# A change to a kernel

A Trainium2 kernel in raw Bass. Each change is traced through the code before it is run; then its result is given, and at the end why.

## The inputs

From the reference program:

~~~python
D_MODEL = 1024
BATCH = 1
SEQ = 256
DEPTH = 2
GRID_W = 64
CTX_LEN = 256
Q_BLOCK = 128
ROPE_BASE = 10000.0
EPS = 1e-6
MLA_HEADS = 8
MLA_NOPE = 64
MLA_ROPE = 32
MLA_QK = MLA_NOPE + MLA_ROPE
MLA_V = 64
MLA_Q_RANK = 384
MLA_KV_RANK = 256
GQA_HEADS = 8
GQA_KV_HEADS = 2
GQA_GROUP = GQA_HEADS // GQA_KV_HEADS
GQA_DIM = 64
FOUR_GROUPS = 4
FOUR_GROUP_DIM = 128
FOUR_WIDTH = FOUR_GROUPS * FOUR_GROUP_DIM
D_FF = 2816
CONV_W = 3
N_BRANCH = 3
KV_COLS = MLA_KV_RANK + MLA_ROPE + 2 * GQA_KV_HEADS * GQA_DIM
Q_COLS = MLA_Q_RANK + GQA_HEADS * GQA_DIM
FOUR_START = KV_COLS + Q_COLS
GATE_START = FOUR_START + FOUR_WIDTH
IN_COLS = GATE_START + N_BRANCH * D_MODEL
N_MIXERS = 3
D_HEAD = 64
ROT_DIM = D_HEAD // 4
ROPE_THETA = 500000.0
PLE_DIM = 256
RMS_EPS = 1e-6
NEG_INF = -1e30
N_NORMS = 8
A_PAIRS = ((128, 1), (512, 4), (2048, 16))
A_HEADS = 8
A_BLOCK = 64
B_HEADS = 16
B_KV_HEADS = 4
B_RADIUS = 128
B_BLOCK = 128
C_HEADS = 16
NA_ROWS = 8
NA_COLS = 16
NA_QC = 16
def setup_inputs(seed=0):
    out = dict(first_inputs(seed))
    for name, value in second_inputs(seed + 1).items():
        if name != "x":
            out[name + "_2"] = value
    return out
def setup_inputs(seed=0):
    import zlib
    import numpy as np
    out = dict(_drawn_inputs(seed))
    spreads = {}
    factors = {'g_norm1': 8.0,
     'g_norm2': 5.304,
     'g_cq': 8.0,
     'g_ckv': 8.0,
     'g_qn_mla': 8.0,
     'g_kn_mla': 8.0,
     'g_qn_gqa': 8.0,
     'g_kn_gqa': 8.0,
     'conv_b': 6.952,
     'b_sink_2': 8.0,
     'norm_g_2': 8.0}
    for name, (base, spread) in spreads.items():
        noise = np.random.default_rng([zlib.crc32(name.encode()), seed]).standard_normal(out[name].shape)
        drawn = base * np.exp(spread * noise) if base else spread * noise
        out[name] = __import__('jax').numpy.asarray(drawn.astype(out[name].dtype))
    for name, factor in factors.items():
        out[name] = (out[name] * factor).astype(out[name].dtype)
    return out
~~~

## The kernel

This version passes the check below. Parts that the changes do not touch are left out, as marked.

~~~python
from contextlib import ExitStack
import itertools
import numpy as np
import concourse.bass as bass
from concourse import mybir
F32 = mybir.dt.float32
F32R = mybir.dt.float32r
ALU = mybir.AluOpType
ACT = mybir.ActivationFunctionType
AX_X = mybir.AxisListType.X
P = 128
T = 256
NT = T // P
# ... lines 14 to 18 left out
T_COS = T // 2 + 1
# ... lines 20 to 22 left out
GQA_H, GQA_KV, DH = 8, 2, 64
FG, FD = 4, 128
# ... lines 25 to 36 left out
A_G, A_H = 3, 8
A_PAIRS = ((128, 1), (512, 4), (2048, 16))
B_H, B_KV = 16, 4
# ... lines 40 to 43 left out
SK, SN = 2, 512
TURN_LAG, VALUE_LAG = 3, 4
# ... lines 46 to 49 left out
CTX, LAT = 0, 1
# ... lines 51 to 76 left out
MOD_SLOTS, MOD_W = 4, 32
# ... lines 78 to 80 left out
    def __init__(self, kind, counts, before, l=None, s=None, which=None, splits=None, full=None, kc=None, units=None,
                 w=None, conv=None, name=None, heads=None, chunks=None, part=None, j=None, half=None, dup=None, wide=None, blocks=None, pad=None, mod=None):
# ... lines 83 to 85 left out
        self.j, self.half, self.dup, self.wide, self.blocks, self.pad, self.mod = j, half, dup, wide, blocks, pad, mod
# ... lines 87 to 94 left out
    def attend(name, heads, blocks, s, mod=None):
# ... lines 96 to 184 left out
    stages, before = [], dict.fromkeys(COUNTS, 0)
    for kind, counts, args in out:
        stages.append(Stage(kind, counts, before, **args))
        before = {k: before[k] + counts[k] for k in COUNTS}
# ... lines 189 to 193 left out
def turn_banks(st, s):
    per = st.blocks * 2 * P // SN
    return [st.tk + per * s + j for j in range(per)]
# ... lines 197 to 211 left out
    if st.kind not in ("gates", "up") or st.units < 2 * PAIRS:
# ... lines 213 to 218 left out
def rounds(st, j, i, h, ring, lead=0):
    per = len(slot_shapes(st.kc))
    return i * (PAIRS * per // ring) + ((st.n + lead + j * per + h) // ring + 1)
def over_units(eng, st, body, chain=None, steps=0):
# ... lines 223 to 240 left out
def at(x, n=1):
    return slice(x, x + n) if isinstance(x, int) else bass.ds(x, n)
def wait_count(eng, sem, value):
    if not isinstance(value, int) or value > 0:
        eng.wait_ge(sem, value)
# ... lines 246 to 253 left out
        self.eng, self.sem, self.n, self.extra = eng, sem, 0, 0
# ... lines 255 to 260 left out
def build(nc, dram, out):
    with ExitStack() as ctx:
        def sem(name):
            return ctx.enter_context(nc.semaphore(name))
# ... lines 265 to 281 left out
        rden = sb("rden", [P, 16])
# ... lines 283 to 312 left out
        sizes = [("qkv", NT * C_GATE), ("qT", MLA_H * T), ("qgT", GQA_H // 2 * T), ("gT", 24 * T), ("kT", MLA_H * 2 * T),
                 ("kgT", GQA_KV * 2 * T), ("v", 2 * NT * MLA_H * MLA_V), ("vg", 2 * NT * GQA_KV * DH)]
        o1, n1 = offsets(sizes)
        W_A, W_B = 3 * A_G * A_H * DH, (B_H + 2 * B_KV) * DH
        sizes = [("qkv", NT * W_A), ("qT", 12 * T), ("kT", 12 * T), ("sm", 4 * 513), ("mask", N_MASK + N_ORDER), ("pT", DEPTH * 2 * T)]
        o2, n2 = offsets(sizes)
        (qkv1, qT1, qgT, gT, kT1, kgT, v1, vg, oThi1, oTlo1, fThi1, fTlo1,
         qkvA, qkvB, kdupB, sgate, sgained, qT2, kT2, sm, mask, order, pT, phi, plo, oThi2, oTlo2, fThi2, fTlo2) = region(max(n1, n2), [
             ("b1_qkv", 0, [P, NT, C_GATE], F32),
             ("b1_qT", o1["qT"], [P, MLA_H, T], F32),
             ("b1_qgT", o1["qgT"], [P, GQA_H // 2, T], F32),
             ("b1_gT", o1["gT"], [P, 24, T], F32),
             ("b1_kT", o1["kT"], [P, MLA_H, 2 * T], F32),
             ("b1_kgT", o1["kgT"], [P, GQA_KV, 2 * T], F32),
             ("b1_v", o1["v"], [P, 2 * NT, MLA_H, MLA_V], F32),
             ("b1_vg", o1["vg"], [P, 2 * NT, GQA_KV, DH], F32),
# ... lines 329 to 334 left out
             ("b2_kdup", 8192, [P, NT, B_KV, 2, DH], F32),
# ... lines 336 to 354 left out
        kdup1 = sil.reshape([P, 2 * T])[:, :].rearrange("p (t k e d) -> p t k e d", t=NT, e=2, d=DH)
# ... lines 356 to 361 left out
        ident = const("ident", P)
# ... lines 363 to 370 left out
        G0 = [ctx.enter_context(nc.psum_tensor(f"G{b}", [P, SN], F32)) for b in range(2)]
        S = ctx.enter_context(nc.psum_tensor("S", [P, 4 * SN], F32))
        TB = [ctx.enter_context(nc.psum_tensor(f"TB{b}", [P, SN], F32)) for b in range(2)]
# ... lines 374 to 401 left out
        rs_ready = sem("rs_ready")
        rows_ready = sem("rows_ready")
        s_done = sem("s_done")
        max_done = sem("max_done")
        exp_done = sem("exp_done")
        latent_turned = sem("latent_turned")
# ... lines 408 to 413 stand in the diff
        gate_diag = sem("gate_diag")
        final_rows = sem("final_rows")
        conv_mid = sem("conv_mid")
        conv_done = sem("conv_done")
        silu_done = sem("silu_done")
        ffn_done = sem("ffn_done")
# ... lines 420 to 443 left out
        pair_done = sem("pair_done")
        pair_free = sem("pair_free")
# ... lines 446 to 468 left out
        mods = [st for st in STAGES if st.mod]
        mod_base = {st: sum(z.mod[2] for z in mods[:n]) for n, st in enumerate(mods)}
        def mod_source(st, i):
            l, first, count, _ = st.mod
# ... lines 473 to 487 left out
        def value_bank(st, p):
            return G0[0] if st.mod else G0[p % 2]
        def lead_steps(st, n):
            last = max(st.mod[3])
# ... lines 492 to 524 left out
        def split_weights(st, j, i, k, on_slot, which=None):
# ... lines 526 to 533 left out
        def over_chunks(eng, st, split, before, between, after, chain=None, steps=0):
# ... lines 535 to 548 left out
        def loaded(n):
            if not isinstance(n, int):
                return slice(0, SK), slice(0, SN)
# ... lines 552 to 559 left out
            return slice(0, shapes[h]), slice(0, width)
# ... lines 561 to 586 left out
        def pick(q, outs):
            srcs = [TB[q % 2][0:dst.shape[0], n * T:(n + 1) * T] for n, (dst, _, _) in enumerate(outs)]
            return [(src, dst, sc, bi) for src, (dst, sc, bi) in zip(srcs, outs)]
        def turned(st):
# ... lines 591 to 593 left out
            elif st.kind == "gqat":
                keys = slice(st.s * T, (st.s + 1) * T)
                outs = [(kgT[:, g, keys], None, None) for g in range(GQA_KV)]
                if st.full:
                    outs += [(qgT[:, c, :], None, None) for c in range(GQA_H // 2)]
            elif st.kind == "mlat" and not st.full:
                keys = slice(st.s * T, (st.s + 1) * T)
# ... lines 601 to 604 left out
        def prob_banks(st, s):
            to = probT[s // 2 % 2]
            nb, t = st.blocks, s % 2
            per = SN // P
            return [(q, [(TB[q % 2][:, :].rearrange("p (c n) -> p c n", c=per),
                          to[:, n * per:(n + 1) * per, t * P:(t + 1) * P], None, None)])
                    for n, q in enumerate(turn_banks(st, s))]
        def before(st, kind):
            return [z for z in STAGES[:STAGES.index(st)] if z.kind == kind][-1]
        def parts_of(st):
            if st.kind != "ctrans":
                return {}
            return {q: (2 * n, 2 * n + len(parts)) for n, (q, parts) in enumerate(turned(st))}
# ... lines 618 to 624 left out
        def _(sp):
# ... lines 626 to 715 left out
        def _(pe):
            def mod_unit(st, i):
                g = mod_base[st] + i
                pe.wait_ge(mod_full[g % 2], 16 * MOD_SLOTS * SK * (g // 2 + 1))
                for c in range(SK):
                    for z in range(MOD_SLOTS):
                        mm = pe.matmul(G0[1][z * MOD_W:(z + 1) * MOD_W - 2 * i, :], silz[:, z * SK + c, 2 * i:MOD_W],
                                       modw[:, g % 2 * MOD_SLOTS + z, c, :], start=i == 0 and c == 0,
                                       stop=i == st.mod[2] - 1 and c == SK - 1, skip_group_check=True)
                mm.then_inc(mod_used, 1)
            def mod_fold(st):
                pe.wait_ge(mod_copied, mods.index(st) + 1)
                n = 2 * st.mod[2]
                for q in range(SN // P):
                    mm = pe.matmul(G0[1][:, q * n:(q + 1) * n], modsum[:, q * P:(q + 1) * P], fold[:, MOD_W // 2 - n:],
                                   start=True, stop=True, skip_group_check=True)
                mm.then_inc(mod_folded, 1)
            def turn_rows(st, n):
# ... lines 734 to 737 left out
                for c in range(2):
                    c0 = (2 * n + c) * P
                    for t in range(NT):
                        mm = pe.matmul(turned_banks(st)[n][:, c * T + t * P:c * T + (t + 1) * P], resid[st.s][:, t, c0:c0 + P],
                                       diag2[:, t, :], start=True, stop=True, skip_group_check=True)
                mm.then_inc(turned_done, 2)
            def turn_sum(st):
                wait_count(pe, rows_ready, st.rr - 2 * NT)
                for t in range(NT):
                    for q in (0, 2, 1, 3):
                        mm = pe.matmul(half_turned(st, q)[:, t * P:(t + 1) * P], resid[LAT][:, t, q * P:(q + 1) * P], ident,
                                       start=t == 0 and q < 2, stop=False, is_transpose=True, skip_group_check=True)
                mm.then_inc(old_turned, 1)
                for t in range(NT):
                    pe.wait_ge(factor_diag, NT * seams.index(st) + t + 1)
                    for q in (0, 2, 1, 3):
                        mm = pe.matmul(half_turned(st, q)[:, t * P:(t + 1) * P], seam_rows(st)[:, t, q * P:(q + 1) * P], diag2[:, t, :],
                                       start=False, stop=True, skip_group_check=True)
                        if t == NT - 1 and q >= 2:
                            mm.then_inc(turned_done, 2)
            def turn_half(st, hf):
# ... lines 759 to 761 left out
                for t in range(NT):
                    pe.wait_ge(rows_ready, st.rr - 2 * NT + hf * NT + t + 1 - (hf and st in seams))
                    for q in (0, 2, 1, 3):
                        c = hf * KD // 2 + q
                        tr = pe.transpose(half_turned(st, c)[:, t * P:(t + 1) * P], resid[LAT][:, t, c * P:(c + 1) * P], ident)
                        if t == NT - 1 and q >= 2:
                            tr.then_inc(turned_done, 2)
            def turn_by_row(st):
                for b in range(2):
                    wait_count(pe, bank_free[b], st.u + 2 - PAIRS)
                for t in range(NT):
                    pe.wait_ge(diag_done, NT * st.ng + t + 1)
                    for c in range(KD):
                        mm = pe.matmul(turned_banks(st)[c // 2][:, c % 2 * T + t * P:c % 2 * T + (t + 1) * P],
                                       resid[st.s][:, t, c * P:(c + 1) * P], diag2[:, t, :], start=True, stop=True, skip_group_check=True)
                        if t == NT - 1 and c % 2:
                            mm.then_inc(turned_done, 2)
            def product(st, hi, lo, fm, inner_unit=None):
# ... lines 780 to 788 left out
                def passes(b, j, r, kc, c0, n, first, last, fresh, pieces):
                    out_ = acc(st, j, b)
                    if not fm:
                        rows_ = slice(b * P, (b + 1) * P)
                        for c in range(kc):
                            w_hi, w_lo = whi[:, r, c, 0:n], wlo[:, r, c, 0:n]
                            h_hi, h_lo = hi[:, c0 + c, rows_], lo[:, c0 + c, rows_]
                            for z, (x, w) in enumerate(((h_hi, w_hi), (h_hi, w_lo), (h_lo, w_hi))):
# ... lines 797 to 800 left out
                                mm = pe.matmul(out_[:, 0:n], x, w, start=first and c == 0 and z == 0,
                                               stop=last and c == kc - 1 and z == 2, skip_group_check=True)
                        return mm
                    for m in range(2):
                        w0 = m * (SN // 2) + b * P if st.kind == "up" else (2 * b + m) * P
                        for c in range(kc):
# ... lines 807 to 811 left out
                            for z, (w, x) in enumerate(terms):
# ... lines 813 to 817 left out
                                if (m * kc + c) * 3 + z in pieces:
                                    for cols_ in (slice(0, PIECE), slice(PIECE, T)):
                                        mm = pe.matmul(o[:, cols_], w, x[:, cols_], start=False, stop=False, skip_group_check=True)
                                    continue
                                mm = pe.matmul(o, w, x, start=first and c == 0 and m == 0 and z == 0,
                                               stop=last and c == kc - 1 and z == len(terms) - 1, skip_group_check=True)
                    return mm
                def unit(k, j, i):
# ... lines 826 to 853 left out
                    if isinstance(k, int) and k == 0 and by_residue(st):
                        pe.wait_ge(rs_ready, st.rq)
                        pe.wait_ge(ld_mask, 48)
                        for to in range(NT):
                            for t in range(NT):
                                mm = pe.matmul(TB[0][:, to:to + 1], order[:, t, to, :], rs[:, t, 1:2], start=t == 0, stop=t == NT - 1)
                        mm.then_inc(order_done, 1)
# ... lines 861 to 867 left out
            def transposes(q, blocks, parts=P):
# ... lines 869 to 871 left out
                for n, blk in enumerate(blocks):
                    tr = pe.transpose(TB[b][0:parts, n * P:(n + 1) * P], blk, ident)
                tr.then_inc(tr_done[b], 1)
            def turn_heads(st, n0, n1):
                src, w = (qkvB, 0) if st.dup else (qkvA, A_G * A_H * DH)
# ... lines 877 to 887 left out
            def attention(st):
                pairs_ = head_pairs(st)
                nb, n = st.blocks, 2 * len(pairs_)
                heads2 = before(st, "qkt") if st.name != "own" else None
                def scores(s):
                    name, c, _ = pairs_[s // 2]
                    rows_q = slice(s % 2 * P, (s % 2 + 1) * P)
                    parts = []
                    for j in range(2):
                        lo = slice(j * DH, (j + 1) * DH)
                        if name == "mla":
                            h = 2 * c + j
                            parts.append([(qT1[0:QK, h, rows_q], kT1[0:QK, h, 0:nb * P])])
                        elif name == "gqa":
                            parts.append([(qgT[lo, c, rows_q], kgT[lo, 2 * c // (GQA_H // GQA_KV), 0:nb * P])])
                        elif name == "b":
                            parts.append([(qT2[lo, c, rows_q], kT2[lo, 2 * c // (B_H // B_KV), :])])
                        else:
                            parts.append([(qT2[lo, g * A_H // 2 + c, rows_q],
                                           kT2[lo, g * A_H // 2 + c, rows_q if g else slice(0, T)]) for g in range(A_G)])
# ... lines 908 to 910 left out
                    for both in zip(*parts):
                        for j, (q, k) in enumerate(both):
                            w = k.shape[-1]
                            mm = pe.matmul(S[:, at_[j]:at_[j] + w], q, k, start=True, stop=True, skip_group_check=True)
                            at_[j] += w
                    mm.then_inc(s_done, 1)
                def turn(s):
                    blocks = [prob[:, s % 3, j, c * P:(c + 1) * P] for j in range(2) for c in range(nb)]
                    banks = turn_banks(st, s)
# ... lines 920 to 939 stand in the diff
                            if name == "mla":
                                v = v1[:, z, h, :]
                            elif name == "gqa":
                                v = vg[:, z, h // (GQA_H // GQA_KV), :]
                            elif name == "b":
                                v0 = (B_H + B_KV + h // (B_H // B_KV)) * DH
                                v = qkvB[:, z, v0:v0 + DH]
                            else:
                                v0 = (2 * A_G * A_H + max(0, z - 1) * A_H + h) * DH
                                v = qkvA[:, z if z < NT else t, v0:v0 + DH]
                            mm = pe.matmul(G[j * DH:(j + 1) * DH, rows_q], v, turned_[:, j * nb + z, rows_q],
                                           start=z == 0, stop=z == nb - 1, skip_group_check=True)
                    if t == 1:
                        mm.then_inc(pair_done, 1)
                def latent_pair(m):
                    count = 4 * latents.index(mlat) + m + 1
                    pe.wait_ge(latent_keys, count)
                    pe.wait_ge(latent_queries, count)
                branches = STAGES[STAGES.index(st) + 1]
                mlat = before(st, "mlat") if st.name == "own" else None
                wait_units(pe, bank_free, st.u)
                for s in range(n + VALUE_LAG):
                    if mlat and s < 2:
# ... lines 963 to 967 left out
                    if mlat and s == TURN_LAG:
                        latent_pair(3)
                    if heads2 and s in (2, 4):
                        ready = heads2.counts["tk"] if s == 4 else 2 if heads2.dup else 2 * A_G
                        wait_transposed(pe, tr_free, heads2.tk + ready)
                    if s < n:
                        scores(s)
                    if heads2 and s < 4:
# ... lines 976 to 981 stand in the diff
                        product(branches, oThi1, oTlo1, True, 0)
                    if s >= VALUE_LAG:
                        values(s - VALUE_LAG)
                if st.mod:
                    mod_fold(st)
            pe.wait_ge(silz_done, 2)
            for st in STAGES:
                if st.kind == "mod":
                    for i in range(st.mod[2]):
                        mod_unit(st, i)
                        if i == 1:
                            for n in range(KD // 2):
# ... lines 994 to 1021 left out
                elif st.kind == "gqat":
                    transposes(st.tk, [kdup1[:, t, g].rearrange("p e d -> p (e d)") for g in range(GQA_KV) for t in range(NT)])
# ... lines 1024 to 1027 left out
                elif st.kind == "four1":
                    for b in range(2):
                        c0 = C_F + (2 * st.part + b) * FD
                        wait_count(pe, bank_free[b], st.u + 1 - PAIRS)
                        for t in range(NT):
                            mm = pe.matmul(acc(st, 0, b)[:, 0:T], qkv1[:, t, c0:c0 + FD], dft_t[:, t, :], start=t == 0, stop=t == NT - 1)
                        mm.then_inc(extra_done[b], 1)
                elif st.kind == "four2":
                    for g in range(FG):
                        b = g % 2
                        wait_count(pe, bank_free[b], st.u + g // 2 + 1 - PAIRS)
                        pe.matmul(acc(st, g // 2, b)[:, 0:T_COS], const("cd", FD), spectrum[g][:, 0:T_COS], start=True, stop=True,
                                  skip_group_check=True)
                        pe.matmul(acc(st, g // 2, b)[:, T_COS:T], const("sd", FD), spectrum[g][:, T_COS:], start=True, stop=True,
                                  skip_group_check=True).then_inc(extra_done[b], 1)
                elif st.kind == "mlat" and st.full:
# ... lines 1044 to 1046 left out
                    for n, bank_ in enumerate(latent_banks(st)):
# ... lines 1048 to 1050 left out
                        for z, (h, t) in enumerate(itertools.product((h0, h0 + 1), range(NT))):
                            tr = pe.transpose(bank_[0:QK, z * P:(z + 1) * P], src[:, t, h * QK:(h + 1) * QK], ident)
# ... lines 1053 to 1064 left out
                elif st.kind == "br":
                    if st.part == 0 and first_branch(before(st, "attn"), MLA_H + GQA_H) is not None:
# ... lines 1067 to 1085 left out
        def _(act):
# ... lines 1087 to 1118 left out
            def evac(q, parts):
                act.wait_ge(tr_done[0], q // 2 + 1)
                for src, dst, scale, bias in parts:
                    if scale is None:
                        ins = act.copy(dst, src)
                    elif bias is None:
                        ins = act.activation(dst, src, ACT.Copy, scale=scale)
                    else:
                        ins = act.activation(dst, src, ACT.Identity, scale=scale, bias=bias)
                ins.then_inc(tr_free[0], 1)
# ... lines 1129 to 1144 left out
            act.wait_ge(mod_used, mods[0].mod[2])
            for n in range(LEAD - 1):
                hi_part(act, n, n, n // RAW + 1, n // SPLIT + 1)
            for st in STAGES:
# ... lines 1149 to 1156 left out
                for q, parts in turned(st)[:TURNED[st.dup][0] if st.kind == "qkt" else None]:
                    if q % 2 == 0:
                        evac(q, parts)
                        if st.kind == "qkt" and q == st.tk:
                            act.activation(warm[:, :], ident[:, 0:1], ACT.Exp)
# ... lines 1162 to 1202 left out
                elif st.kind == "gates":
# ... lines 1204 to 1211 left out
                    def scaled_rows(prep):
                        for t in range(NT):
                            act.wait_ge(rs_ready, prep.rq + t + 1)
                            act.copy(vg[:, prep.s * NT + t], qkv1[:, t, C_VG:C_CQ].rearrange("p (k d) -> p k d", d=DH))
                            for z, (c0, n) in enumerate(((0, KV_RANK), (C_CQ, Q_RANK))):
                                c = slice(c0, c0 + n)
# ... lines 1218 to 1247 left out
                elif st.kind == "attn":
                    if st.name == "own":
                        act.activation(warm[:, :], ident[:, 0:1], ACT.Exp)
                    pairs_ = head_pairs(st)
                    width, n = st.blocks * P, 2 * len(pairs_)
                    scale = 1.0 if st.name == "own" else DH ** -0.5
                    heads2 = before(st, "qkt") if st.name != "own" else None
# ... lines 1255 to 1272 stand in the diff
                            if s >= 3:
                                for q in turn_banks(st, s - 3):
                                    act.wait_ge(tr_done[q % 2], q // 2 + 1)
                            for j in range(2):
                                if st.name == "own":
                                    s0 = (2 * (s % 2) + j) * SN
                                    src, dst = S[:, s0:s0 + width], prob[:, s % 3, j, 0:width]
                                else:
                                    w = width + (st.name == "b")
# ... lines 1282 to 1294 stand in the diff
                            for h in [h for h, step_ in enumerate(lead_steps(st, n)) if step_ == s]:
                                act.wait_ge(mod_used, mod_base[st] + st.mod[2])
# ... lines 1297 to 1304 stand in the diff
                    act.wait_ge(extra_done[0], st.x + 1)
                    act.copy(gtB[:, 0:SN], acc(st, 0, 0)).then_inc(bank_free[0], 1)
                elif st.kind == "up" and st.conv:
                    def middle(k, j, i):
                        for b in range(2):
                            v = k * 2 + (st.v + b)
# ... lines 1311 to 1340 left out
                elif st.kind == "qkv":
                    rows_out = qkvA if st.w[0] == "a_wqkv_2" else qkvB
# ... lines 1343 to 1378 left out
                elif st.kind == "wo1":
                    def half_squares(k, b):
                        act.wait_ge(half_ready, 4 * wo1s.index(st) + 2 * k + b + 1)
                        c = slice(k * SN, (k + 1) * SN)
# ... lines 1383 to 1402 left out
        def _(dve):
# ... lines 1404 to 1425 left out
            def evac(q, parts):
                dve.wait_ge(tr_done[1], q // 2 + 1)
                for src, dst, scale, bias in parts:
                    if scale is None:
                        ins = dve.tensor_copy(dst, src)
                    elif bias is None:
                        ins = dve.tensor_scalar(dst, src, scale, None, ALU.mult)
                    else:
                        ins = dve.tensor_scalar(dst, src, scale, bias, ALU.mult, ALU.add)
                ins.then_inc(tr_free[1], 1)
# ... lines 1436 to 1438 left out
            def over_heads(ap, h):
                return ap.unsqueeze(1).to_broadcast([P, h, ap.shape[-1]])
            def per_head(ap, d):
                return ap.unsqueeze(2).to_broadcast([P, ap.shape[-1], d])
            def gate_matrix(st):
                g = modT[:, st.l, st.part * KD:(st.part + 1) * KD, st.s].unsqueeze(2).to_broadcast([P, KD, P])
                dve.tensor_tensor(diag[st.part].rearrange("p (k n) -> p k n", k=KD), over_heads(ident, KD), g, ALU.mult)\
# ... lines 1446 to 1451 left out
            def rope(src, dst, tab, t, h, tmpa, tmpb):
                cos, sin, half = rope_tab[tab]
                n = h * 2 * half
                def both(a):
                    return a[:, t * half:(t + 1) * half].unsqueeze(1).unsqueeze(1).to_broadcast([P, h, 2, half])
                x4 = src.rearrange("p h (e d) -> p h e d", e=2)
                a4, b4 = (z[:, 0:n].rearrange("p (h e d) -> p h e d", e=2, h=h) for z in (tmpa, tmpb))
                step(dve.tensor_tensor(a4, x4, both(cos), ALU.mult))
                link(dve.tensor_tensor(b4, x4, both(sin), ALU.mult))
# ... lines 1461 to 1467 left out
            def prep_rows(st):
# ... lines 1469 to 1471 left out
                for t in range(NT):
# ... lines 1473 to 1480 left out
                    head_squares(q1[:, t, C_KG:C_VG], GQA_KV, DH, ms[:, t, 2:4], scratch)
                    w = 4
                    if st.full:
                        head_squares(q1[:, t, C_QG:C_F], GQA_H, DH, ms[:, t, 4:12], scratch)
# ... lines 1485 to 1494 left out
                for t in range(NT):
                    dve.wait_ge(rs_ready, st.rq + t + 1)
                    if st not in shared:
                        link(dve.tensor_copy(vg[:, st.s * NT + t], q1[:, t, C_VG:C_CQ].rearrange("p (k d) -> p k d", d=DH)))
# ... lines 1499 to 1503 left out
                    groups = [(C_KG, GQA_KV, 2, "kg")] + ([(C_QG, GQA_H, 4, "qg")] if st.full else [])
                    for c0, h, m, gain in groups:
                        x3 = q1[:, t, c0:c0 + h * DH].rearrange("p (h d) -> p h d", h=h)
# ... lines 1507 to 1590 left out
            def half_row(post, t, hf):
                st = STAGES[STAGES.index(post) - 1]
                dve.wait_ge(bank_free[t], st.u + hf + 1)
                c = slice(hf * SN, (hf + 1) * SN)
                y, x = sgained if post.j == 7 else ybuf, resid[LAT][:, t, c]
                dve.scalar_tensor_tensor(x, y[:, t, c], rs[:, t, 0:1], x, ALU.mult, ALU.add).then_inc(rows_ready, 1)
            def factor(post, t):
                dve.wait_ge(rs_ready, post.rq + t + 1)
                dve.tensor_scalar(diag2[:, t, :], ident, rs[:, t, 0:1], None, ALU.mult).then_inc(factor_diag, 1)
# ... lines 1600 to 1607 left out
            def row_diag(st, t):
                dve.wait_ge(rs_ready, st.rq + t + 1)
                dve.tensor_scalar(diag2[:, t, :], ident, rs[:, t, 0:1], None, ALU.mult).then_inc(diag_done, 1)
# ... lines 1611 to 1623 left out
            sinks = rows[:, ROWS["sink"]:ROWS["sink"] + B_H]
            link(dve.tensor_scalar(sinks, sinks, float(DH) ** 0.5, None, ALU.mult))
            for l in range(DEPTH):
                for name, d in (("qn", QK), ("qg", DH)):
# ... lines 1628 to 1630 left out
            link(dve.tensor_reduce(fold, ident.rearrange("p (z c) -> p c z", c=MOD_W)[:, MOD_W // 2:, :], AX_X, ALU.add))
            def mod_copy(st):
                dve.wait_ge(mod_used, mod_base[st] + st.mod[2])
# ... lines 1634 to 1636 left out
            def mod_columns(st, free):
                l, first, count, _ = st.mod
# ... lines 1639 to 1642 left out
                bias = col(f"bmod{l}", first * per, count * per).rearrange("p (i q) -> p q i", q=per).unsqueeze(3)\
                    .to_broadcast([P, per, count, 2])
# ... lines 1645 to 1648 left out
                g = col(f"g{which + 1}{l}", 0, KD).unsqueeze(2).to_broadcast([P, KD, 2])
                dve.scalar_tensor_tensor(amul[:, l, which], sc, 1.0, g, ALU.add, ALU.mult).then_inc(mod_done, 1)
            for st in STAGES:
# ... lines 1652 to 1678 left out
                for q, parts in turned(st) if st.kind != "qkt" else turned(st)[1:TURNED[0][0] * (1 - st.dup)]:
                    if q % 2 == 1:
                        evac(q, parts)
# ... lines 1682 to 1684 left out
                if st.kind == "norm2":
# ... lines 1686 to 1713 left out
                    if st.wide:
                        for t in range(NT):
                            dve.wait_ge(rs_ready, st.rq + t + 1)
                            dve.tensor_scalar(diag2[:, t, :], ident, rs[:, t, 1:2], None, ALU.mult).then_inc(diag_done, 1)
                elif st.kind == "mod":
# ... lines 1719 to 1726 left out
                elif st.kind == "in":
# ... lines 1728 to 1735 left out
                    if st.part in (0, 2):
# ... lines 1737 to 1744 left out
                        for _ in work:
# ... lines 1746 to 1758 left out
                elif st.kind == "gates":
# ... lines 1760 to 1764 left out
                    for _ in rows_work:
# ... lines 1766 to 1780 left out
                elif st.kind == "attn":
                    pairs_ = head_pairs(st)
                    width, n = st.blocks * P, 2 * len(pairs_)
                    banks_ = S.reshape([P, 4, SN])
                    heads2 = before(st, "qkt") if st.name != "own" else None
                    if st.name == "a":
                        dve.wait_ge(ld_mask, 48)
                    pair0 = st.a // 2
                    def weighted(p):
                        out_, o, r = osum[:, p % 2, :], value_bank(st, p)[:, 0:T], osum[:, 2 + p % 2, :]
# ... lines 1791 to 1796 stand in the diff
                    for s in range(n + VALUE_LAG + 2):
                        if st.mod and s >= VALUE_LAG + 2 and s % 2 == 0:
                            weighted((s - VALUE_LAG - 2) // 2)
                        if s < n:
                            g = st.a + s
                            m = g % 4 * 2
                            dve.wait_ge(s_done, g + 1)
                            if st.name == "own":
                                dve.tensor_reduce(nmx[:, m:m + 2], banks_[:, 2 * (s % 2):2 * (s % 2) + 2, 0:width], AX_X, ALU.max,
                                                  negate=True).then_inc(max_done, 1)
                            else:
                                if s >= 2:
                                    dve.wait_ge(exp_done, 2 * (g - 1))
                                m0, c = 0 if st.name == "a" else A_KEYS, pairs_[s // 2][1]
# ... lines 1811 to 1818 left out
                                dve.tensor_scalar(nmx[:, m:m + 2], nmx[:, m:m + 2], -float(DH) ** -0.5, None, ALU.mult).then_inc(max_done, 1)
                        if heads2 and s < 4:
                            for q, parts in turned(heads2)[slice(*TURNED[heads2.dup][s:s + 2])]:
                                if q % 2 == 1:
                                    evac(q, parts)
                        if 2 <= s < n + 2:
                            g = st.a + s - 2
                            m = slice(g % 8 * 2, g % 8 * 2 + 2)
                            dve.wait_ge(exp_done, 2 * g + 2)
                            dve.reciprocal(rden[:, m], den[:, m]).then_inc(rden_ready, 1)
                        if TURN_LAG <= s < n + TURN_LAG:
                            for q, parts in prob_banks(st, s - TURN_LAG):
                                if q % 2 == 1:
                                    p = (s - TURN_LAG) // 2
                                    if p >= 2:
                                        dve.wait_ge(pair_done, pair0 + p - 1)
                                    evac(q, parts)
                        if not st.mod and s >= VALUE_LAG + 3 and s % 2 == 1:
                            weighted((s - VALUE_LAG - 3) // 2)
                        if st.mod and s == n + VALUE_LAG - 1:
                            mod_copy(st)
                        if st.mod:
                            for h in [h for h, step_ in enumerate(lead_steps(st, n)) if step_ == s]:
                                lo_part(dve, st.n + h, st.n + h, None, None)
                    if st.mod:
                        mod_columns(st, 1 + st.pad)
                        dve.wait_ge(mod_done, mods.index(st) + 1)
                    dve.wait_ge(pair_free, pair0 + len(pairs_))
                    dve.tensor_copy(ssq[:, 0, 3:4], mhalf[:, 0:1]).then_inc(bank_free[0], 1 + st.pad)
                    if not st.mod:
# ... lines 1849 to 1898 left out
                elif st.kind == "up" and st.conv:
                    gate_matrix(gates[[z.u > st.u for z in gates].index(True)])
                    def taps(k, j, b):
                        v = k * 2 + (st.v + b)
                        def tap(a, w):
                            n = k * 2 + (b + a * NF)
                            lo = slice(0, T - 1)
                            hi = slice(1, T)
# ... lines 1907 to 1926 left out
                elif st.kind == "up":
                    def times(k, j, i):
                        if isinstance(k, int) and k == 0:
                            dve.wait_ge(rsb_ready, wides.index(st) + 1)
                        for b in range(2):
                            bank(st, b, k)
                            dve.tensor_tensor(av[:, b], acc(st, j, b).rearrange("p (a t) -> p a t", a=2),
                                              rsB[:, :].unsqueeze(1).to_broadcast([P, 2, T]), ALU.mult).then_inc(bank_free[b], 1)
# ... lines 1935 to 1940 left out
                elif st.kind == "qkv":
                    rows_out = qkvA if st.w[0] == "a_wqkv_2" else qkvB
# ... lines 1943 to 1951 left out
                    def lo_and_rope(k, j, i):
                        left = 2 * (k > 0) if rope2.dup else 4 * (k >= 2 * A_G)
# ... lines 1954 to 1964 left out
                    if rope2.dup:
                        evac(*turned(STAGES[STAGES.index(rope2) + 1])[1])
                    for _ in work:
# ... lines 1968 to 1987 left out
                elif st.kind == "pgate":
                    def gate_gain(k, j, i):
                        if k == 0:
                            dve.wait_ge(gain_loaded, 16 * (st.pn + 1))
                        for b in range(2):
                            c = slice(k * SN, (k + 1) * SN)
# ... lines 1994 to 1996 left out
                elif st.kind == "pproj":
                    def embed(k, j, i):
                        for b in range(2):
                            bank(st, b, k)
                            c = slice(k * SN, (k + 1) * SN)
                            dve.tensor_tensor(ybuf[:, b, c], acc(st, j, b), sgate[:, b, c], ALU.mult).then_inc(embedded, 1)
                        for b in range(2):
                            c = slice(k * SN, (k + 1) * SN)
# ... lines 2005 to 2027 left out
        def _(pool):
# ... lines 2029 to 2097 left out
def tables():
# ... lines 2099 to 2117 left out
    parts = [np.eye(P), tiles(np.concatenate([ct[:, :T_COS], s_t[:, 1:T_COS - 1]], 1)), cd, sd, tiles(cm), tiles(sm_), tiles(cg), tiles(sg),
# ... lines 2119 to 2160 left out
~~~

## The check

Each version is built for the chip and then run in the instruction-level simulator with its race detector on. The run must end, and the outputs must be finite and agree with the reference within bounds. A version can fail by a data race, a semaphore race, a deadlock, NaN or inf, wrong values, a read of memory that it has not written, or a refusal by the build. The simulator fills memory that was never written with NaN and refuses most reads of bytes that still belong to an earlier tile.

## Change 1, to the kernel above

~~~diff
--- before.py
+++ after.py
@@ -408,6 +408,7 @@
         latent_keys = sem("latent_keys")
         latent_queries = sem("latent_queries")
         rden_ready = sem("rden_ready")
+        rden_turned = sem("rden_turned")
         rden_spread = sem("rden_spread")
         four_sums = sem("four_sums")
         four_hi = sem("four_hi")
@@ -920,20 +921,27 @@
                     for z, q in enumerate(banks):
                         pe.wait_ge(exp_done, 2 * (st.a + s) + (2 if len(banks) == 1 else z + 1))
                         transposes(q, blocks[z * SN // P:(z + 1) * SN // P])
+                def factors(s):
+                    t, p = s % 2, s // 2
+                    G = value_bank(st, p)
+                    pe.wait_ge(rden_ready, st.a + s + 1)
+                    if t == 0:
+                        wait_count(pe, rden_spread, st.a // 2 + p - (0 if st.mod else 1))
+                    m = (st.a + s) % 8 * 2
+                    for j in range(2):
+                        mm = pe.matmul(G[j * DH:(j + 1) * DH, T + t * P:T + (t + 1) * P],
+                                       rden[:, m + j:m + j + 1].to_broadcast([P, DH]), ident, start=True, stop=True, skip_group_check=True)
+                    if t == 1:
+                        mm.then_inc(rden_turned, 1)
                 def values(s):
                     name, c, _ = pairs_[s // 2]
                     t, p = s % 2, s // 2
                     G, turned_ = value_bank(st, p), probT[p % 2]
                     for q in turn_banks(st, s):
                         pe.wait_ge(tr_free[q % 2], q // 2 + 1)
-                    pe.wait_ge(rden_ready, st.a + s + 1)
                     if t == 0:
                         wait_count(pe, pair_free, st.a // 2 + p - (0 if st.mod else 1))
                     rows_q = slice(t * P, (t + 1) * P)
-                    m = (st.a + s) % 8 * 2
-                    for j in range(2):
-                        pe.matmul(G[j * DH:(j + 1) * DH, T + t * P:T + (t + 1) * P],
-                                  rden[:, m + j:m + j + 1].to_broadcast([P, DH]), ident, start=True, stop=True, skip_group_check=True)
                     for z in range(nb):
                         for j in range(2):
                             h = 2 * c + j
@@ -976,6 +984,7 @@
                         turn_heads(heads2, *TURNED[heads2.dup][s:s + 2])
                     if TURN_LAG <= s < n + TURN_LAG:
                         turn(s - TURN_LAG)
+                        factors(s - TURN_LAG)
                     if st.mod and s in st.mod[3]:
                         mod_unit(st, st.mod[3].index(s))
                     if st.mod and s == first_branch(st, n):
@@ -1255,18 +1264,27 @@
                     hi = operand(st)[0]
                     pair0 = st.a // 2
                     def spread(p):
-                        act.wait_ge(pair_done, pair0 + p + 1)
+                        act.wait_ge(rden_turned, pair0 + p + 1)
+                        if p >= 2:
+                            act.wait_ge(pair_free, pair0 + p - 1)
                         act.copy(osum[:, 2 + p % 2, :], value_bank(st, p)[:, T:2 * T]).then_inc(rden_spread, 1)
                     def sums_hi(p):
                         act.wait_ge(pair_free, pair0 + p + 1)
                         act.copy(hi[:, pairs_[p][2], :], osum[:, p % 2, :]).then_inc(opnd_hi, 1)
                     for s in range(n + VALUE_LAG + 4):
                         g = st.a + s
-                        if st.mod and s >= VALUE_LAG + 2 and s % 2 == 0 and s < n + VALUE_LAG + 2:
-                            spread((s - VALUE_LAG - 2) // 2)
+                        if TURN_LAG + 2 <= s < n + TURN_LAG + 2 and s % 2 == 1:
+                            spread((s - TURN_LAG - 2) // 2)
                         if heads2 and s < 4:
                             for q, parts in turned(heads2)[slice(*TURNED[heads2.dup][s:s + 2])]:
                                 if q % 2 == 0:
+                                    evac(q, parts)
+                        if TURN_LAG <= s < n + TURN_LAG:
+                            for q, parts in prob_banks(st, s - TURN_LAG):
+                                if q % 2 == 0:
+                                    p = (s - TURN_LAG) // 2
+                                    if p >= 2:
+                                        act.wait_ge(pair_done, pair0 + p - 1)
                                     evac(q, parts)
                         if s < n:
                             act.wait_ge(max_done, g + 1)
@@ -1282,13 +1300,6 @@
                                     src, dst = sm[:, s % 2, j, 0:w], prob[:, s % 3, j, 0:w]
                                 act.activation(dst, src, ACT.Exp, scale=scale, bias=nmx[:, g % 4 * 2 + j:g % 4 * 2 + j + 1],
                                                accum_out=den[:, g % 8 * 2 + j:g % 8 * 2 + j + 1]).then_inc(exp_done, 1)
-                        if TURN_LAG <= s < n + TURN_LAG:
-                            for q, parts in prob_banks(st, s - TURN_LAG):
-                                if q % 2 == 0:
-                                    p = (s - TURN_LAG) // 2
-                                    if p >= 2:
-                                        act.wait_ge(pair_done, pair0 + p - 1)
-                                    evac(q, parts)
                         if st.mod:
                             if VALUE_LAG + 2 < s < n + VALUE_LAG + 2 and s % 2 == 1:
                                 sums_hi((s - VALUE_LAG - 3) // 2)
@@ -1297,8 +1308,6 @@
                                 hi_part(act, st.n + h, st.n + h, (st.n + h) // RAW + 1, (st.n + h) // SPLIT + 1)
                         elif s >= VALUE_LAG + 2 and s % 2 == 0:
                             p = (s - VALUE_LAG - 2) // 2
-                            if p < len(pairs_):
-                                spread(p)
                             if p:
                                 sums_hi(p - 1)
                 elif st.kind == "gate_rows":
@@ -1791,6 +1800,7 @@
                         if st.name == "a":
                             out_, o, r = by_token(out_), by_class(o), by_class(r)
                         dve.wait_ge(rden_spread, pair0 + p + 1)
+                        dve.wait_ge(pair_done, pair0 + p + 1)
                         if p >= 2:
                             dve.wait_ge(opnd_lo, st.sa + p - 1)
                         dve.tensor_tensor(out_, o, r, ALU.mult).then_inc(pair_free, 1)
~~~

### Trace

1. The hunks, in order.
- Semaphores: `rden_turned` is new.
- PE `factors(s)`: the two broadcast-`rden` matmuls leave `values` for a function of their own. They write columns T:2T of `value_bank`, wait on `rden_ready` and (t == 0) `rden_spread`, and increment `rden_turned` at t == 1.
- PE loop: `factors(s - TURN_LAG)` follows `turn(s - TURN_LAG)`.
- ACT `spread`: waits on `rden_turned`, and on `pair_free` from p = 2, where it waited on `pair_done`. It runs at odd s from 5.
- ACT: the evacuation of even TB banks moves ahead of the exponentials; the old block and the old non-mod `spread` call are removed.
- DVE `weighted`: gains a wait on `pair_done`.

2. Does the moved ACT evacuation close a cycle? Take s = 7. The evacuation needs turn(4), which PE issues in its step 7 after scores(7). The lines where scores waits for S are left out; S has two halves by s % 2, so reuse concerns exp(5), which ACT issued in step 5. turn(4) needs exp(4), also earlier. The `pair_done` wait has p = 2 and value pair0 + 1: pair 0 ends with values(1), in PE step 5. values(1) needs turn(1) evacuated, which ACT does in step 4. exp(7) needs scores(7), which precedes turn(4) on PE. `prob[:, s % 3]` is rewritten after turn(4) has signalled. For s = 3 the heads2 evacuations precede prob evacuations on both sides. No cycle shows.

3. Do the new semaphore counts meet? For pair p, factors(2p) is in PE step 2p+3 and factors(2p+1) in step 2p+4, so `rden_turned` reaches pair0 + p + 1 in step 2p+4. spread(p) is in ACT step 2p+5. The `rden_ready` needed by factors(2p+1) is pair 2p+1's reciprocal, in DVE step 2p+3. One increment per pair agrees with pair0 = st.a // 2. The last spread, p = n/2 - 1, falls at s = n + 3, inside the bound n + 5.

4. Does factors(2p) wait for a spread that waits for it? With `st.mod`, it needs `rden_spread` at pair0 + p, that is spread(p-1), at the head of ACT step 2p+3. That needs factors(2p-1), in PE step 2p+2. It also needs weighted(p-3) through `pair_free`, in DVE step 2p, whose `pair_done` comes from PE step 2p-1. Without `st.mod` the requirement is one pair older, and weighted(p-2), needed by spread(p), is in DVE step 2p+3 while spread(p) is in ACT step 2p+5. These waits point backwards.

5. Are the osum rows safe? spread(p) writes `osum[:, 2 + p % 2, :]`, last read by weighted(p-2). The new wait `pair_free` ≥ pair0 + p - 1 is met by weighted(p-2). weighted(p) waits on `rden_spread` for that row and on `pair_done` for the values, so both its sources are written. This closes.

6. Are the operands of `factors` legal, and its accumulation safe? The operands are the same fp32 broadcast and `ident` as before. Each output is 128 columns in half the partitions. `start=True` clears the bank's written bits over its two quadrants, per the Trainium skill's PSUM page. Each `values` call opens and ends its groups without a `factors` inside, and data stay when bits are cleared. Hence factors(2p+2), between values(2p) and values(2p+1), does not damage a sum. `rden` slot g % 8 is four pairs deep. No fault here.

7. What does PE do in the value bank while `spread` reads it? `spread(p)` reads `value_bank(st, p)[:, T:2 * T]`. `values` writes `G[j * DH:(j + 1) * DH, rows_q]`, columns 0:T of the same tensor. G0 is `[P, SN]` fp32 with SN = 512, so 2 KiB per partition: one bank. The columns are disjoint, but the bank and all four quadrants are shared.

8. Is there an order between these two? Take p = 0. In PE step 4, factors(1) increments `rden_turned`, then values(0) follows in the same step. values(0) waits on `tr_free` of turn(0) and, at t == 0, on `pair_free` at pair0 - 1 or pair0. Turn(0)'s even bank is evacuated in ACT step 3, its odd bank in DVE step 3. None of these waits depends on spread(0), in ACT step 5. Conversely, spread(0) now waits only for `rden_turned`; the removed `act.wait_ge(pair_done, pair0 + p + 1)` was the wait covering values(0) and values(1). ACT and PE may therefore use this bank together.

9. Does another wait order them indirectly? ACT reaches step 5 after exp(4), whose scores(4) precede values(0) on PE, so that gives nothing. values(1), in PE step 5, needs turn(1), evacuated in ACT step 4, before spread(0); its `pair_free` wait exists only at t == 0. So, without `st.mod`, values(1) is unordered with spread(0) also. For a middle pair, p = 2, spread(2) is in ACT step 9 and values(5) in PE step 9: values(5) needs turn(5), evacuated in step 8, and spread(2) needs factors(5) of PE step 8 and weighted(0). Without `st.mod`, again no edge. The last pair has the same gap.

10. Is the reverse side clean? weighted(p) reads columns 0:T on DVE. Without `st.mod`, factors(2p+4) is the next factor write to that bank and waits for spread(p), not for weighted(p). The old `values` put its `pair_free` wait ahead of the factor matmuls; that protection now comes after them. With `st.mod` the bank is always G0[0], so factors(2p+3) in PE step 2p+6 can meet weighted(p) in DVE step 2p+6. This is a second unguarded pair of the same kind.

11. Does disjointness of columns excuse it? The Trainium skill's PSUM page says that a TensorE write with a ScalarE or VectorE read in one bank and quadrant collides even at disjoint columns, that hardware raises an error without arbitrating, and that guarding goes by bank and quadrant. Finite element-wise data would otherwise be right, since each element has an ordered writer and reader.

12. Weighing: the waits traced without a cycle, and the element-level data are ordered. The fault is the lost `pair_done` wait in `spread`: ACT reads G0 while PE runs `values` in that bank, with nothing between them in any pair. The `factors` against `weighted` pair comes after it. The forecast is a PSUM bank conflict reported as a race at the first attention stage; what remains open is only whether the detector counts disjoint columns of a bank.

Verdict before the run: it fails with a data race (chance of passing: 17 in 100).

### Result

The version failed with a data race.

~~~text
PsumBankConflict: PSUM bank conflict (core 0): Activation READ(G0) and the earlier PE WRITE(G0) both use PSUM bank 0, partitions 0-31, and nothing orders them: the earlier instruction is PE instruction #1045 and engine Activation is only synchronized with PE instructions through #1034.
Prior Instruction I-4405 :  PE Matmult out=[dt.float32@G0_set:[[512, 64], [1, 128]]] in=[dt.float32@probT0_set+256:[[2048, 128], [1, 128]], dt.float32@b1_v_set+512:[[2048, 128], [1, 64]]] start_tensor_calc=False stop_tensor_calc=True tile_size=(128, 64) tile_position=(0, 0) 
Current Instruction I-20158 : ACT TensorCopy wait:S[rden_turned]>=1 out=[dt.float32@cbuf_set+512:[[1024, 128], [1, 256]]] in=[dt.float32@G0_set+256:[[512, 128], [1, 256]]]  update:S[rden_spread]++1
~~~

## Trying a fix

Step 8 found it: ACT's `spread`, waiting `rden_turned` >= 1, reads `G0+256`, while PE #1045, a `values` matmul into columns 0:128, lies past #1034. `values` must await `rden_spread`. Step 10's pair, `factors` against `weighted`, is the same slip and needs its own `pair_free` wait.

~~~diff
--- before.py
+++ after.py
@@ -926,6 +926,6 @@
                     G = value_bank(st, p)
                     pe.wait_ge(rden_ready, st.a + s + 1)
-                    if t == 0:
-                        wait_count(pe, rden_spread, st.a // 2 + p - (0 if st.mod else 1))
+                    if t == (1 if st.mod else 0):
+                        wait_count(pe, pair_free, st.a // 2 + p - (0 if st.mod else 1))
                     m = (st.a + s) % 8 * 2
                     for j in range(2):
@@ -941,5 +941,5 @@
                         pe.wait_ge(tr_free[q % 2], q // 2 + 1)
                     if t == 0:
-                        wait_count(pe, pair_free, st.a // 2 + p - (0 if st.mod else 1))
+                        wait_count(pe, rden_spread, st.a // 2 + p + 1)
                     rows_q = slice(t * P, (t + 1) * P)
                     for z in range(nb):
~~~

`values(2p)` now follows `spread(p)`, which needs only `factors(2p+1)`, issued earlier in PE step 2p+4. The moved `pair_free` wait keeps `factors` off `weighted`: with `st.mod` at t == 1, else at t == 0. With `st.mod` it also orders `spread(p)` after `weighted(p-1)`. The new risk is a deadlock through unprinted waits in `product` or `hi_part`; the printed waits all point backwards, so a pass is likely. Chance of passing: 86 in 100.

The patched version passed the check.

The pass confirms that the `rden_spread` and `pair_free` waits together suffice; neither was tested alone, and the patched version was not run on a chip. It cures the fault, and gives up any overlap of `values(2p)` with `spread(p)`. Two phrases of the forecast are false. "needs only `factors(2p+1)`": from p = 2 `spread` also waits on `pair_free`. "all point backwards": `values(2p)`, PE step 2p+4, waits for ACT step 2p+5. The unprinted waits were left open.

## Why change 1 failed

The rule is in the Trainium skill's PSUM page: two engines must be kept apart by bank and quadrant, and a TensorE write against a ScalarE read collides even at disjoint columns. Before the change, `act.wait_ge(pair_done, pair0 + p + 1)` in `spread` and the `pair_free` wait ahead of the factor matmuls supplied the order. A chip would be harmed whenever the accesses overlap: the page reports `PSUM_COLLISION`, status 1004 and mostly wrong read data.

The trace in hindsight. The forecast was right. Steps 7 and 8 decided it: one bank, and no wait from `spread(0)` back to `values(0)`.

Step 3 says "pair 2p+1's reciprocal"; `rden_ready` counts steps, so it is step 2p+1's, in DVE step 2p+3 as stated. Step 8 gives turn(0) an "even bank" and an "odd bank"; with nb = 2, `st.blocks * 2 * P // SN` is 1, so it has one bank, evacuated by one engine. Step 9's turn(1) "evacuated in ACT step 4" can likewise be DVE, and so can step 2's "which ACT does in step 4". Neither alters the finding.

The result settles step 12's doubt about disjoint columns. Step 10's second pair, `factors` against `weighted`, is not in the message, which names one conflict only; the patched version orders it too, so no run shows it alone. Step 2 leaned on left-out score waits. The trace also missed a pair of reads: with `st.mod`, in the last two pairs `spread(p)` waited only for `weighted(p-2)`, so it could meet `weighted(p-1)` in `G0[0]`. The patch orders that pair through `factors(2p+1)`.

To carry over. When a change moves a reader's wait to an earlier signal, check that every access by another engine to the same PSUM bank and quadrant, reads included, is still ordered against the reader, whichever columns it touches.
